# A change to a kernel

A Trainium2 kernel in Tile. Each change is traced through the code before it is run; then its result is given, and at the end why.

## The inputs

From the reference program:

~~~python
D_MODEL = 1024
BATCH = 1
SEQ = 1024
DEPTH = 2
DEC_BATCH = 8
DEC_SEQ = 1
PAST_LEN = 8192
PAGE_SIZE = 128
HEAD_DIM = 64
MIX_W = D_MODEL
GROUP_W = MIX_W // 4
N_NSA_HEADS = GROUP_W // HEAD_DIM
N_NSA_KV = 1
NSA_G = N_NSA_HEADS // N_NSA_KV
L_CMP = 32
L_SLC = 64
N_SEL = 16
WINDOW = 512
CMP_HID = 4 * HEAD_DIM
Q_BLOCK = 64
N_HG_HEADS = GROUP_W // HEAD_DIM
HG_DK = HEAD_DIM
HG_DV = HEAD_DIM
HG_CHUNK = 64
POOL_SIZES = (2, 4, 8, 16)
POOL_CH = GROUP_W // len(POOL_SIZES)
POOL_BUF = max(POOL_SIZES) - 1
N_MEM = 256
N_MEM_HEADS = 4
MEM_HD = GROUP_W // N_MEM_HEADS
ROPE_THETA = 10000.0
EPS = 1e-6
IN_WIDTHS = (N_NSA_HEADS * HEAD_DIM, 6 * N_NSA_KV * HEAD_DIM, 3 * N_NSA_HEADS,
             GROUP_W, GROUP_W, GROUP_W, GROUP_W, GROUP_W, MIX_W)
IN_W = sum(IN_WIDTHS)
kernel_name = 'hybrid_nsa_hgrn2_pool_memory_decode_step'
~~~

The reference program's inputs, by name, type and shape:

~~~text
x_prompt: float32 [1, 1024, 1024]
x_sample: float32 [8, 1, 1024]
mem_prompt: float32 [1, 256, 1024]
cache_nsa: float32 [2, 640, 128, 4, 1, 64]
cache_nsa_win: float32 [2, 8, 512, 2, 1, 64]
state_hgrn: float32 [2, 8, 4, 64, 64]
state_pool: float32 [2, 8, 15, 256]
cache_mem: float32 [2, 8, 256, 2, 4, 64]
page_table: int32 [8, 64]
norm_g: float32 [2, 1024]
w_in: float32 [2, 1024, 2956]
w_out: float32 [2, 1024, 1024]
nsa_qn: float32 [2, 64]
nsa_kn: float32 [2, 3, 64]
cmp_pe: float32 [2, 2, 32, 64]
cmp_w1: float32 [2, 2, 2048, 256]
cmp_w2: float32 [2, 2, 256, 64]
hg_lb: float32 [2, 256]
hg_on: float32 [2, 256]
pool_w: float32 [2, 4, 64, 64]
pool_scale: float32 [2, 256]
mem_norm: float32 [2, 1024]
w_mem_kv: float32 [2, 1024, 512]
mem_qn: float32 [2, 64]
mem_kn: float32 [2, 64]
~~~

## The kernel

This version passes the check below. Parts that the changes do not touch are left out, as marked.

~~~python
import math
import numpy as np
import concourse.bass as bass
import concourse.tile as tile
from concourse import mybir
from concourse.bass import ds
F32 = mybir.dt.float32
F32R = mybir.dt.float32r
BF = mybir.dt.bfloat16
I32 = mybir.dt.int32
U32 = mybir.dt.uint32
U8 = mybir.dt.uint8
# ... lines 13 to 16 left out
PSUM = bass.MemoryType.PSUM
DRAM = bass.MemoryType.DRAM
D = 1024
T = 1024
# ... lines 21 to 33 left out
def _const_array():
    cols = {}
    parts = []
    at = 0
    def put(name, a):
# ... lines 39 to 42 left out
        cols[name] = (at, a.shape[1])
# ... lines 44 to 49 left out
    n = np.arange(32)
    put("vcmp", (t >= 31))
    inv = (10000.0 ** (-np.arange(32, dtype=np.float64) / 32)).astype(np.float32)
    pos = np.concatenate([t, np.full((128, 1), 8192)], 1).astype(np.float32)
    ang = (pos[:, :, None] * inv[None, None, :]).astype(np.float64)
    b32 = np.arange(32) // 4
    put("g4", b32[:, None] == np.arange(8)[None, :])
    put("moff", np.where(b32[:, None] == np.arange(8)[None, :], 0.0, NEG))
    put("iota64", np.tile(np.arange(64), (8, 1)))
    put("tok2", (2 * (i % 64))[:, None])
    put("i32", (i % 32)[:, None])
    put("bd16", np.repeat(np.eye(8), 16, 1))
    w = np.array([[2, 8], [4, 16]])[i // 64]
    put("invw", 1.0 / w)
    cnt = np.minimum(w[:, :, None], np.arange(16)[None, None, :] + 1)
    put("invc", (1.0 / cnt).reshape(128, -1))
    put("bones", (i[:, None] // 64) == (i[None, :] // 64))
    at1 = at
    put("mcmp", np.where(32 * n[None, None, :] + 31 <= t[:, :, None], 0.0, NEG).reshape(128, -1))
    put("cos", np.cos(ang).reshape(128, -1))
    put("sin", np.sin(ang).reshape(128, -1))
    for lv in LEVELS:
        same = (i[:, None] // (2 * lv)) == (i[None, :] // (2 * lv))
        put(f"lev{lv}", same & (i[:, None] % (2 * lv) < lv) & (i[None, :] % (2 * lv) >= lv))
    put("mdiag", np.where(i[None, :] <= i[:, None], 0.0, NEG))
    put("mfar", np.where(i[None, :] > i[:, None], 0.0, NEG))
    return np.concatenate(parts, 1), cols, at1
CONST, COLS, NCONST = _const_array()
class Lane:
    def __init__(self, pool, pre, alias=None, own=None, **tags):
        self.pool, self.pre, self.alias, self.own, self.tags = pool, pre, alias or {}, own or {}, tags
        self.at, self.use = {}, {}
    def __call__(self, tag):
        tag = self.alias.get(tag, tag)
        if tag == "h" and hasattr(self, "x"):
            return self.x("x")
        if tag in self.own:
# ... lines 87 to 92 stand in the diff
class Net:
    def __init__(self, tc, nc, a):
        self.tc, self.nc, self.a = tc, nc, a
        self.n = 0
    def mm3(self, out, lh, ll, rh, rl, first, last):
        mm = self.nc.tensor.matmul
        mm(out, lh, rh, start=first, stop=False)
        mm(out, lh, rl, start=False, stop=False)
        mm(out, ll, rh, start=False, stop=last)
    def c(self, name):
        o, n = COLS[name]
        return self.cst[:, o:o + n]
    def cc(self, pool, name):
        o, n = COLS[name]
        t = pool.tile([128, n], F32, name=name, bufs=1)
        self.nc.sync.dma_start(t, self.a["cst"][:, o:o + n])
        return t
    def split(self, hi, lo, src, scale=None, hi_eng="act", lo_eng="pool"):
        nc = self.nc
        if hi_eng == "act":
            if scale is None:
                nc.scalar.copy(hi, src)
            else:
                nc.scalar.mul(hi, src, scale)
        elif scale is None:
            nc.vector.tensor_copy(hi, src)
        else:
            nc.vector.tensor_scalar(hi, src, scale, None, op0=OP.mult)
        e = nc.gpsimd if lo_eng == "pool" else nc.vector
        if scale is None:
            e.tensor_tensor(lo, src, hi.bitcast(F32), op=OP.subtract)
        else:
            nc.vector.scalar_tensor_tensor(lo, src, scale, hi.bitcast(F32), op0=OP.mult, op1=OP.subtract)
    def rsqrt(self, y, x, pool, tag="rs"):
        nc = self.nc
        p, n = x.shape[0], x.shape[1]
        it = pool.tile([128, n], I32, name=f"{tag}i", tag=f"{tag}i")[:p]
        tt = pool.tile([128, n], F32, name=f"{tag}t", tag=f"{tag}t")[:p]
        nc.vector.tensor_scalar(it, x.bitcast(I32), 1, None, op0=OP.logical_shift_right)
        nc.vector.tensor_scalar(y.bitcast(I32), it, -1.0, float(0x5F3759DF), op0=OP.mult, op1=OP.add)
        for _ in range(3):
# ... lines 134 to 136 left out
    def setup(self, ctx):
        tc, nc, a = self.tc, self.nc, self.a
        self.cp = ctx.enter_context(tc.tile_pool(name="const", bufs=1))
# ... lines 140 to 145 left out
        self.lev = {lv: self.cp.tile([128, 128], U8, name=f"levm{lv}") for lv in LEVELS}
        self.half = self.cp.tile([128, 1], F32, name="half")
        nc.vector.memset(self.half, 0.5)
# ... lines 149 to 155 left out
        self.qmd = self.dp.tile([128, 9, 256], F32, name="qmd")
        self.qkvd = self.dp.tile([128, 9, 640], F32, name="qkvd")
        self.gtd = self.dp.tile([NB, 4, 3], F32, name="gtd")
        self.kvd = self.dp.tile([T, 128], F32, name="kvd")
        self.hgd = self.dp.tile([4, 128, TT], F32, name="hgd")
        self.hvd = self.dp.tile([128, 9, 256], F32, name="hvd")
        self.mkvd = self.dp.tile([128, 2, 512], F32, name="mkvd")
        self.od = self.dp.tile([8, 128, TT], F32, name="od")
        self.kctd = self.dp.tile([L, NB, 64, 256], F32, name="kctd")
        self.vcd = self.dp.tile([L, 16, 128, 64], F32, name="vcd")
        self.zero = self.cp.tile([128, 1], F32, name="zero")
        nc.gpsimd.memset(self.zero, 0.0)
        self.phase = 0
    def late_setup(self, tp):
        nc, a = self.nc, self.a
        nc.vector.tensor_copy(self.identr, self.ident)
        nc.vector.tensor_copy(self.mdiag, self.cc(tp, "mdiag"))
        nc.vector.tensor_copy(self.mfar, self.cc(tp, "mfar"))
        for lv in LEVELS:
            nc.vector.tensor_copy(self.lev[lv], self.cc(tp, f"lev{lv}"))
        nc.sync.dma_start(self.pts, a["page_table"].rearrange("(o b) p -> o (b p)", o=1))
        pf = tp.tile([1, NB * PAGES], F32, name="pf")
        nc.vector.tensor_copy(pf, self.pts)
        ps = self.psT()
        nc.tensor.matmul(ps, self.ones[0:1], pf, start=True, stop=True)
        pv = ps.rearrange("p (g j two) -> p g j two", j=4, two=2)[:, :, 2:4]
        for l in range(L):
            off = tp.tile([128, 1], F32, name="off")
            nc.vector.tensor_scalar(off, self.c("tok2"), 0.5, float(l * NPHYS * 64), op0=OP.mult, op1=OP.add)
            for e in range(2):
                hs = slice(e * 64, e * 64 + 64)
                nc.vector.tensor_scalar(self.idxc[hs, l].rearrange("p (g j) -> p g j", j=2), pv[hs, :, :, e], 64.0, off[hs],
                                        op0=OP.mult, op1=OP.add)
    def psS(self):
        return self.lane("s")
    def psT(self):
# ... lines 192 to 197 stand in the diff
        return [i for i in self.nc.cur_bb.bb.instructions[i0:] if i.engine == ET.PE]
    def after(self, x):
        from contextlib import nullcontext
        k = min(int(x * len(self.steps)), len(self.steps)) - 1
        return self.tc.issue_after(self.steps[k]) if k >= 0 else nullcontext()
    def tr(self, out, in_):
        self.nc.tensor.transpose(out, in_, self.ident[:in_.shape[0], :in_.shape[0]])
    def xsrc(self, l, i):
        a = self.a
        if l == 0:
            return (a["x_prompt"][0, i * 128:(i + 1) * 128] if i < NT else a["x_sample"][:, 0])
        return self.x1[i * 128:min((i + 1) * 128, TT)]
    def norm_T(self, x, p, gB, xp, hTh, hTl, col):
        nc = self.nc
        h = xp.tile([128, D], F32, name="h")
        st = xp.tile([128, 4], F32, name="xst")
        nc.scalar.activation(h[:p], x[:p], AF.Square, accum_out=st[:p, 0:1])
        nc.vector.tensor_scalar(st[:p, 1:2], st[:p, 0:1], 1.0 / D, EPS, op0=OP.mult, op1=OP.add)
        self.rsqrt(st[:p, 2:3], st[:p, 1:2], xp)
        nc.vector.scalar_tensor_tensor(h[:p], x[:p], st[:p, 2:3], gB[:p], op0=OP.mult, op1=OP.mult)
        for g in range(2):
            ps = self.psT()
            pv = ps.rearrange("p (k t) -> p k t", t=128)[:, :, :p]
            for k in range(4):
                self.tr(pv[:, k], h[:p, (g * 4 + k) * 128:(g * 4 + k + 1) * 128])
            hi = hTh[:, g * 4:g * 4 + 4, col:col + p]
            nc.scalar.copy(hi, pv)
            nc.vector.tensor_tensor(hTl[:, g * 4:g * 4 + 4, col:col + p], pv, hi.bitcast(F32), op=OP.subtract)
    def alloc_hT(self, l, hp):
        nc, a = self.nc, self.a
        self.hTh = hp.tile([128, KT, TT], F32R, name="hTh")
        self.hTl = hp.tile([128, KT, TT], F32R, name="hTl")
        self.hS = hp.tile([128, KT, 40], F32R, name="hS")
        nc.vector.tensor_copy(self.hS.rearrange("p k c -> p (k c)"), self.zero.to_broadcast([128, KT * 40]))
    def norm_tile(self, l, i, x, gB, xp):
        nc = self.nc
# ... lines 234 to 249 left out
    def tokmajor(self, w, n, i, pieces, out, xp, lo_out=False):
        nc = self.nc
        mm = nc.tensor.matmul
        if not isinstance(w[0], list):
            w = [[x[:, k] for k in range(KT)] for x in w]
        ps = self.psA()
# ... lines 256 to 271 left out
    def stageA1(self, l, wp, xp):
# ... lines 273 to 277 left out
        for g in range(3):
# ... lines 279 to 281 left out
            for i in range(3 * g, 3 * g + 3):
                for c in range(2):
                    o = qkv[:128 if i < NT else NB, i - 3 * g, c * 326:c * 326 + 326]
                    ps = self.tokmajor(w2[c], 326, i, self.htok(i), o, xp)
                    if ps is not None:
# ... lines 287 to 291 left out
        for kind, c0 in (("hv", 1164), ("qm", 1676)):
            w = self.load_w(wp, w_in[:, c0:c0 + 256], 256, cap=326, lo_eng="dve")
            for i in range(NT + 1):
# ... lines 295 to 297 left out
                if ps is not None:
# ... lines 299 to 304 left out
    def stageA2(self, l, mts, wp, xp, **kw):
        nc = self.nc
        w_in = self.a["w_in"][l]
        for n, m in enumerate(mts, 1 if self.steps else 0):
            c0, (kind, j) = self.MT[m]
            w = self.load_w(wp, w_in[:, c0:c0 + 128], 128, **kw)
            for c in range(3):
                ps = self.lane("x" if self.steps and 3 * n + c >= 9 and (3 * n + c) % 2 else "a")[:, :344]
# ... lines 313 to 325 left out
    def headnorm(self, x, gain, pool, tag):
# ... lines 327 to 329 left out
        st = pool.tile([128, 3, h], F32, name=f"{tag}st")[:p]
        nc.vector.tensor_tensor(sq, x, x, op=OP.mult)
        nc.vector.tensor_reduce(st[:, 0], sq, axis=AX.X, op=OP.add)
# ... lines 333 to 335 left out
        if gain is not None:
            g = gain.unsqueeze(1).to_broadcast([p, h, 64]) if len(gain.shape) == 2 else gain
            nc.vector.tensor_tensor(x, x, g, op=OP.mult)
    def post_qkv(self, l, qkv, g, xp):
# ... lines 340 to 349 left out
        nc.vector.tensor_reduce(stq[:, :, 0:4], sq, axis=AX.X, op=OP.add)
        nc.vector.tensor_tensor(sq[:, :, 0:3], k3, k3, op=OP.mult)
        nc.vector.tensor_reduce(stq[:, :, 4:7], sq[:, :, 0:3], axis=AX.X, op=OP.add)
# ... lines 353 to 355 left out
        for (x, h0, h, gain) in ((q4, 0, 4, self.qn), (k3, 4, 3, self.kn)):
            gb = gain.unsqueeze(1).to_broadcast([128, 3, h, 64])
            nc.vector.tensor_tensor(x, x, rv[:, :, h0:h0 + h].unsqueeze(3).to_broadcast([128, 3, h, 64]), op=OP.mult)
            nc.vector.tensor_tensor(x, x, gb, op=OP.mult)
            t1 = xp.tile([128, 3, 4, 32], F32, name="rp1", bufs=1)[:, :, :h]
            t2 = xp.tile([128, 3, 4, 32], F32, name="rp2", bufs=1)[:, :, :h]
            cs = self.cos[:, ts].unsqueeze(2).to_broadcast([128, 3, h, 32])
            sn = self.sin[:, ts].unsqueeze(2).to_broadcast([128, 3, h, 32])
            x1, x2 = x[:, :, :, 0:32], x[:, :, :, 32:64]
            t3 = xp.tile([128, 3, 4, 32], F32, name="rp3", bufs=1)[:, :, :h]
            nc.vector.tensor_tensor(t1, x1, cs, op=OP.mult)
            nc.vector.tensor_tensor(t2, x2, sn, op=OP.mult)
            nc.vector.tensor_tensor(t3, x2, cs, op=OP.mult)
            nc.vector.tensor_tensor(x2, x1, sn, op=OP.mult)
            nc.vector.tensor_tensor(x1, t1, t2, op=OP.subtract)
            nc.vector.tensor_tensor(x2, x2, t3, op=OP.add)
        for i in range(3 * g, 3 * g + 3):
            if i < NT:
                nc.sync.dma_start(a["o_nsa_p"][l, 0, i * 128:(i + 1) * 128].rearrange("t c o d -> t (c o d)"),
                                  qkv[:, i - 3 * g, 256:512])
                nc.sync.dma_start(self.kvd[i * 128:(i + 1) * 128], qkv[:, i - 3 * g, 256:384])
                if i >= 4:
                    nc.sync.dma_start(a["o_win_p"][l, 0, (i - 4) * 128:(i - 3) * 128].rearrange("t c o d -> t (c o d)"),
                                      qkv[:, i - 3 * g, 512:640])
            else:
                nc.sync.dma_start(a["o_nsa_s"][l, :, 0].rearrange("b c o d -> b (c o d)"), qkv[:NB, i - 3 * g, 256:512])
                nc.sync.dma_start(a["o_win_s"][l, :, WIN - 1].rearrange("b c o d -> b (c o d)"), qkv[:NB, i - 3 * g, 512:640])
            nc.sync.dma_start(self.qkvd[:, i], qkv[:, i - 3 * g, 0:640])
    def sm_unit(self, S, out, nm, sm):
        self.nc.scalar.activation(out, S, AF.Exp, bias=nm, accum_out=sm)
    def stageC(self, l, cp, rb):
        nc = self.nc
        xp, self.cxp, self.cxn = cp["s"], [cp[f"X{n}"] for n in range(3)], 0
        R = [self.cload(l, 0, g, cp["R"], rb) for g in range(4)]
        W = self.cweights(l, cp)
        X = self.ctrans(R)
        hid = None
# ... lines 393 to 401 stand in the diff
            hid, X = new, nx
        self.ctail(l, 15, hid, W, xp)
    def cpe(self, l, wp):
        nc, a = self.nc, self.a
        pe = wp.tile([16, 2, 2, 64], F32, name="pe")
        peT = wp.tile([128, 2, 16], F32, name="peT")
        for t in range(2):
            for o in range(2):
                nc.sync.dma_start(pe[:, t, o], a["cmp_pe"][l, t].rearrange("(q two) d -> two q d", two=2)[o if t == 0 else 1 - o])
        ps = self.psT()
        for t in range(2):
            self.tr(ps[:, t * 16:t * 16 + 16], pe[:, t].rearrange("q o d -> q (o d)"))
        nc.vector.tensor_copy(peT.rearrange("p t q -> p (t q)"), ps[:, :32])
        return peT
    def cw2(self, l, xp, w2f):
        nc, a = self.nc, self.a
        w2 = xp.tile([128, 2, 2, 2, 64], F32R, name="w2", bufs=1)
        w2h, w2l = w2[:, :, :, 0], w2[:, :, :, 1]
        w2f = w2f.rearrange("p (t k d) -> p t k d", t=2, k=2)
        nc.sync.dma_start(w2f, a["cmp_w2"][l].rearrange("t (k p) d -> p t k d", p=128))
        self.split(w2h, w2l, w2f, 0.5)
        return w2
    def cweights(self, l, cp):
        nc, a = self.nc, self.a
        w1 = [[[cp[f"w{t}"].tile([128, 8, 256], F32R, name=f"w1{p}{t}{c}") for p in "hl"] for c in range(2)] for t in range(2)]
        for t in range(2):
            src = a["cmp_w1"][l, t].rearrange("(q two d) h -> two d q h", two=2, d=64)
            for c in range(2):
                x = 2
                tag = f"X{'hl'[c]}{x}"
                wf = cp[f"X{x}"].tile([128, 8, 256], F32, name=f"st{tag}", tag=tag, bufs=1)
                for o in range(2):
                    nc.sync.dma_start(wf[o * 64:o * 64 + 64], src[o if t == 0 else 1 - o][:, 8 * c:8 * c + 8])
                for h in range(2):
                    hs = slice(4 * h, 4 * h + 4)
                    self.split(w1[t][c][0][:, hs], w1[t][c][1][:, hs], wf[:, hs], lo_eng=("dve", "pool")[c])
        w2 = self.cw2(l, cp["s"], cp["s"].tile([128, 256], F32, name="xs", bufs=2))
        return w1, None, w2, None, self.cbias
    def cload(self, l, u, g, xp, rb):
        nc, a = self.nc, self.a
        parts = []
        for h in range(2):
            n = 6 if h == 0 or u is None else 8
            R = xp.tile([128, 2, n, 64], F32, name=f"R{n}", tag=f"R{n}", bufs=rb if u is not None else 2)
            c1 = n // 2
            dst = R.rearrange("p a (t s) d -> p a t s d", s=c1)[:, :, :, 0:2].rearrange("p a t s d -> p a t (s d)")
            if n == 8:
                at = (u * 4 + g) * 2
                rows = a["cache_nsa"].rearrange("l p (t two) c o d -> (l p t) (two c o d)", two=2)
                for j in range(2):
                    nc.gpsimd.indirect_dma_start(R[:, j].rearrange("p c d -> p (c d)"), None, rows,
                                                 bass.IndirectOffsetOnAxis(ap=self.idxc[:, l, at + j:at + j + 1], axis=0))
            else:
                if u is not None:
                    at = u * 32 + g * 8
                    pages = []
                    for e, a0, an in ((ET.SP, 0, 2), (ET.Activation, 2, 2)):
                        _, p = nc.values_load_multi_w_load_instructions(
# ... lines 460 to 462 left out
                for j in range(4):
                    if u is not None:
# ... lines 465 to 474 left out
    def ctrans(self, Rs):
        nc = self.nc
        X = []
        for t in range(2):
# ... lines 479 to 481 left out
            X.append([pool.tile([128, 16, 128], F32R, name=f"X{p}{n}", bufs=1) for p in "hl"])
        for g, R in enumerate(Rs):
            for t in range(2):
                ps = self.psT()
# ... lines 486 to 488 left out
                hi = X[t][0][:, :, g * 32:g * 32 + 32]
                lo = X[t][1][:, :, g * 32:g * 32 + 32]
                nc.scalar.copy(hi, pv)
                nc.vector.tensor_tensor(lo, pv, hi.bitcast(F32), op=OP.subtract)
        return X
    def cmm(self, X, W, t):
        ps = self.lane("h")
        for q in range(16):
            w = W[0][t][q // 8]
            self.mm3(ps[:, :256], X[0][:, q], X[1][:, q], w[0][:, q % 8], w[1][:, q % 8], q == 0, q == 15)
        return ps
    def csilu(self, hid, n, bB, xp):
# ... lines 501 to 503 left out
        for t in range(2):
            xs = xp.tile([128, 256], F32, name="xs", bufs=2)
            th = xp.tile([128, 256], F32, name="xth", bufs=2)
            if bB is None:
# ... lines 508 to 512 left out
            ps = self.psT()
# ... lines 514 to 519 left out
    def cout(self, hh, hl, n, W):
        w2 = W[2]
        w2h, w2l = w2[:, :, :, 0], w2[:, :, :, 1]
        pk = self.lane("h")
# ... lines 524 to 532 left out
    def ctail(self, l, u, hid, W, xp):
        nc = self.nc
        hh, hl = self.csilu(hid, 128, W[4], xp)
        pk = self.cout(hh, hl, 128, W)
# ... lines 537 to 543 left out
    def cprompt(self, l, wp, xp, other):
# ... lines 545 to 547 left out
        R = self.cload(l, None, 0, xp, 1)
        hid = []
        for t in range(2):
            X = xp.tile([128, 16, 33], F32, name="Xp")
            nc.vector.tensor_copy(X[:, :, 32], peT[:, t])
            ps = self.psT()
            for pr in range(4):
                self.tr(ps[:, pr * 128:pr * 128 + 128], R[pr][t].rearrange("p s d -> p (s d)"))
            nc.vector.tensor_tensor(X[:, :, :32], ps.rearrange("p (b r) -> p r b", r=16),
                                    peT[:, t].unsqueeze(2).to_broadcast([128, 16, 32]), op=OP.add)
            w1 = a["cmp_w1"][l, t].rearrange("(q two d) h -> two d q h", two=2, d=64)
            hp = self.lane("h")
            for c in range(4):
# ... lines 561 to 563 left out
                for q in range(4):
                    nc.tensor.matmul(hp[:33, :256], X[:, 4 * c + q], wf[:, q], start=c + q == 0, stop=c == 3 and q == 3)
                for _ in range([0, 2, 4, 6].count(4 * t + c)):
                    next(other, None)
            hs = xp.tile([33, 256], F32, name="phs")
            nc.vector.tensor_copy(hs, hp[:33, :256])
            hid.append(hs)
            pb = self.psT()
            nc.tensor.matmul(pb[:, :256], self.ones[32:33], hs[32:33], start=True, stop=True)
# ... lines 573 to 576 left out
        for e in range(2):
            hs = slice(e * 64, e * 64 + 64)
            nc.scalar.copy(self.Kc[0:64, e, 0], pk[:64, :32])
            nc.scalar.copy(self.Kc[64:128, e, 0], pk[:64, :32])
            nc.vector.tensor_tensor(self.Kc[hs, e, 1], pk[:64, :32], self.Kc[0:64, e, 0].bitcast(F32), op=OP.subtract)
# ... lines 582 to 589 left out
    def nsa_prompt(self, l, pp, wk, other):
# ... lines 591 to 598 left out
        for i in range(NT):
# ... lines 600 to 602 left out
            for hp in range(2):
# ... lines 604 to 606 left out
                for _ in range([0, 1, 1, 2, 2, 3, 3, 4, 4, 5, 5, 6, 7, 8, 9, 10].count(2 * i + hp)):
                    next(other, None)
    def nsa_prep(self, i, KV, mcmp, wk):
# ... lines 610 to 613 left out
        QS = wk.tile([128, 4, 128], F32R, name="QS")
        tok = slice(i * 128, i * 128 + 128)
        ps = self.psT()
# ... lines 617 to 636 left out
        cp = self.psT()[:, :256].rearrange("p (h s n) -> p h s n", s=2, n=32)
# ... lines 638 to 643 left out
        nc.vector.tensor_reduce(cm, Pc, axis=AX.X, op=OP.max)
        nc.vector.tensor_tensor(Pc, Pc, cm.unsqueeze(2).to_broadcast(bc), op=OP.subtract)
        nc.scalar.activation(Pc, Pc, AF.Exp)
        nc.vector.tensor_reduce(cm, Pc, axis=AX.X, op=OP.add)
# ... lines 648 to 654 left out
    def nsa_unit(self, i, hp, QS, KV, Pc, wk, oT):
# ... lines 656 to 663 left out
        st = wk.tile([128, 4, 4, 2], F32, name="nst")
        nm, sm, ex, wg = [st[:, r, :, :C] for r in range(4)]
        chunks = []
        for e in range(2):
            h = 2 * hp + e
            for br in range(2):
                n = nw if br else nk
                c1 = n if C == 1 else (384 if br else 512)
                for c, (c0, m) in enumerate(((0, c1), (c1, n - c1))[:C]):
# ... lines 673 to 682 left out
                    nc.vector.tensor_reduce(one(nm), S, axis=AX.X, op=OP.max, negate=True)
# ... lines 684 to 693 left out
        else:
            bc = tot.unsqueeze(2).to_broadcast([128, 4, 2])
            nc.vector.tensor_reduce(tot, nm, axis=AX.X, op=OP.min)
# ... lines 697 to 699 left out
            nc.vector.tensor_reduce(tot, sm, axis=AX.X, op=OP.add)
# ... lines 701 to 711 left out
        O = self.psA()
        last = len(jobs) - 1
        for g in range(0, len(jobs), 2):
            pair = jobs[g:g + 2]
            ps = self.psT()
            for j, (c0, _) in enumerate(pair):
                for e in range(2):
                    src = Pc[:, 2 * hp + e] if c0 is None else Pt[:, e, c0:c0 + 128]
# ... lines 720 to 722 left out
            n = 256 * len(pair)
            nc.scalar.copy(ph[:, :n], ps[:, :n])
            nc.vector.tensor_tensor(pl[:, :n], ps[:, :n], ph[:, :n].bitcast(F32), op=OP.subtract)
            for j, (_, V) in enumerate(pair):
# ... lines 727 to 736 left out
    def sample_prep(self, l, pp, sp):
# ... lines 738 to 745 left out
        ps = self.psT()
# ... lines 747 to 757 left out
        for (b0, n) in ((0, 8),):
            nm = f"{b0}_{n}"
            r = 4 * n
            QM = t(f"QM{nm}", [128, n // 2, r])
            nc.gpsimd.memset(QM, 0.0)
            for e in range(2):
                x = QM[e * 64:e * 64 + 64]
                x = bass.AP(tensor=x.tensor, offset=x.offset + 4 * e, ap=[x.ap[0], [r + 8, n // 2], [1, 4]])
                nc.vector.tensor_copy(x, qT[:, b0 + e:b0 + n:2])
            QS = t(f"sQS{nm}", [128, n // 2, 32 + r], F32R)
# ... lines 768 to 774 left out
    def s_softmax(self, S, P, br, sp):
        nc = self.nc
        st = sp.tile([32, 4], F32, name=f"sst{br}")[:S.shape[0]]
        nc.vector.tensor_reduce(st[:, 1:2], S, axis=AX.X, op=OP.max, negate=True)
# ... lines 779 to 782 left out
    def s_pv(self, P, ks, V, sc, sp, new=None):
# ... lines 784 to 786 left out
        ps = self.psT()
        at = 0
        for c, k in enumerate(ks):
            self.tr(ps[:k, c * 32:c * 32 + 32], P[:, at:at + k])
            at += k
        if new is not None:
# ... lines 793 to 799 left out
        O = self.psA()
        for c, k in enumerate(ks):
            nc.tensor.matmul(O[:32], PT[:k, c], V(c), start=c == 0, stop=c == nch - 1)
        pn = ps[:32, 448:512]
        if new is not None:
            nc.tensor.matmul(pn, pnT, new, start=True, stop=True)
# ... lines 806 to 809 left out
        nc.vector.tensor_reduce(x, t.rearrange("p b d -> p d b"), axis=AX.X, op=OP.add)
        if new is not None:
            nc.vector.tensor_tensor(x, pn, x, op=OP.add)
        nc.vector.scalar_tensor_tensor(self.s_R, x, sc, self.s_R, op0=OP.mult, op1=OP.add)
    def s_tokens(self, K, V, ks, br, grp, sp):
# ... lines 815 to 818 left out
        _, QS, gT, vn = self.s_grp[grp]
        Ss = sp.tile([r, n + nb], F32, name=f"Ss{br}")
        pn = self.psA()
# ... lines 822 to 825 left out
        Sg = [self.psS() for _ in cs]
        for p in range(nb // 2):
            for S, (c0, m) in zip(Sg, cs):
                ln = sum(m)
                kh, kl = [sp.tile([128, 512], F32R, name=f"kt{x}", tag=f"kt{x}", bufs=2) for x in "hl"]
                ps = self.psT()
                for e in range(2):
                    at = 0
                    for c, k in enumerate(m):
# ... lines 835 to 852 left out
        st = self.s_softmax(Ss, Ss, br, sp)
        nc.vector.tensor_tensor(st[:, 3:4], st[:, 3:4], gT[:, br:br + 1], op=OP.mult)
        self.s_pv(Ss, ks, V, st[:, 3:4], sp, vn[:, br - 1])
    def sample_window(self, l, sp):
        W = sp.tile([128, NB, 4, 128], F32, name="W")
        for b in range(NB):
            self.nc.sync.dma_start(W[:, b], self.a["cache_nsa_win"][l, b].rearrange("(c p) k o d -> p c (k o d)", p=128))
        self.s_tokens(lambda b, c: W[:, b, c, 0:64], lambda c: W[:, :, c, 64:], [128] * 4, 2, (0, NB), sp)
    def sample_select(self, l, grp, sp):
# ... lines 862 to 865 left out
        QM, _, gT, _ = self.s_grp[grp]
# ... lines 867 to 870 left out
        for q, h in enumerate("hl"):
# ... lines 872 to 877 left out
        st = self.s_softmax(S[:r, :256], Pc, "c", sp)
        nc.vector.tensor_scalar(Pc, Pc, st[:, 3:4], None, op0=OP.mult)
        im = self.psA()
        mm(im[:nb, :256], self.c("g4")[:r, :nb], Pc, start=True, stop=True)
        imp = sp.tile([nb, 128], F32, name="imp")
        nc.vector.tensor_reduce(imp, im[:nb, :256].rearrange("p (n two) -> p n two", two=2), axis=AX.X, op=OP.add)
# ... lines 884 to 905 left out
        for c in range(2):
# ... lines 907 to 911 left out
            nc.vector.tensor_reduce(hf[:, 2, cs], oh, axis=AX.X, op=OP.add)
# ... lines 913 to 916 left out
        ip = self.psA()
# ... lines 918 to 923 left out
        for e in range(4):
            hs = slice(e * 32, e * 32 + 32)
            nc.vector.tensor_scalar(idx[hs].rearrange("p (b s) -> p b s", s=3), iv[hs, :, 0:3, e], 32.0, off[hs], op0=OP.mult, op1=OP.add)
        nc.vector.tensor_copy(num, ip[0:1, :16 * nb])
        rows = a["cache_nsa"].rearrange("l p (t two) c o d -> (l p t) (two c o d)", two=2)
        half = a["cache_nsa"][l].rearrange("p (h t two) c o d -> (p h) t two (c o d)", h=2, two=2)
        G = sp.tile([128, nb, 3, 2, 256], F32, name="G")
        H = sp.tile([96, nb, 2, 128], F32, name="H")
        for b in range(nb):
            for s in range(3):
                nc.gpsimd.indirect_dma_start(G[:, b, s].rearrange("p y c -> p (y c)"), None, rows,
                                             bass.IndirectOffsetOnAxis(ap=idx[:, 3 * b + s:3 * b + s + 1], axis=0))
            _, blks = nc.values_load_multi_w_load_instructions(
                num[0:1, 16 * b + 12:16 * b + 15], engines=[ET.SP], min_val=0, max_val=2 * NPHYS - 1,
                skip_runtime_bounds_check_because="twice a page table entry, plus 0 or 1")
            for e in range(3):
                nc.sync.dma_start(H[e * 32:e * 32 + 32, b], half[ds(blks[e], 1), :, :, 128:256].rearrange("o t y c -> (o t) y c"))
        self.s_pv(Pc, [128, 128], lambda c: Vc[:, c::2], gT[:, 0:1], sp)
        self.s_tokens(lambda b, c: G[:, b, c // 2, c % 2, 128:192] if c < 6 else H[:, b, c % 2, 0:64],
                      lambda c: G[:, :, c // 2, c % 2, 192:] if c < 6 else H[:, :, c % 2, 64:], [128] * 6 + [96] * 2, 1, grp, sp)
    def sample_out(self, sp):
        nc = self.nc
        ps = self.psT()
        self.tr(ps[:64, :32], self.s_R)
        ov = ps[:64, :32].rearrange("p (b h) -> p h b", h=4)
        oy = sp.tile([128, 2, NB], F32, name="oy")
# ... lines 950 to 968 left out
    def others(self, l, mp, mw):
        yield from self.mem_attn(l, mp, mw)
        yield from self.pool_group(l, mp, mw)
    def mem_attn(self, l, mp, wk):
# ... lines 973 to 977 left out
        for i in range(2):
            kv = wk.tile([128, 512], F32, name="mkv", bufs=1)
            nc.sync.dma_start(kv, self.mkvd[:, i])
            ps = self.psT()
# ... lines 982 to 985 left out
            for e in range(2):
                src = pk[e * 64:e * 64 + 64]
                own, oth = slice(e * 64, e * 64 + 64), slice(64 - e * 64, 128 - e * 64)
                nc.scalar.copy(MK[own, e::2, sl], src)
                nc.scalar.copy(MK[oth, e::2, sl], src)
                for hs in (own, oth):
                    nc.vector.tensor_tensor(ML[hs, e::2, sl], src, MK[own, e::2, sl].bitcast(F32), op=OP.subtract)
# ... lines 993 to 995 left out
        for ip in range(4):
            QM = wk.tile([128, 4, 256], F32R, name="QMm", bufs=1)
            for j in range(2):
# ... lines 999 to 1001 left out
                ps = self.psT()
# ... lines 1003 to 1017 left out
    def mem_unit(self, h, e, QM, MK, ML, MV, wk, oT):
        nc = self.nc
        mm = nc.tensor.matmul
        half = slice(e * 64, e * 64 + 64)
# ... lines 1022 to 1027 left out
        st = wk.tile([128, 4, 2], F32, name="mst")
        nc.vector.tensor_reduce(st[:, 1], sv, axis=AX.X, op=OP.max, negate=True)
# ... lines 1030 to 1034 left out
        ps = self.psT()
# ... lines 1036 to 1041 left out
        nc.vector.tensor_tensor(pl, ps, ph.bitcast(F32), op=OP.subtract)
        O = self.psA()
        for k in range(2):
            for x in (ph, pl):
                mm(O[:, :256], MV[:, k, h], x[:, k * 256:k * 256 + 256], start=k == 0 and x is ph, stop=k == 1 and x is pl)
        t1 = wk.tile([64, 256], F32, name="mfold", bufs=1)
        nc.scalar.copy(t1, O[64:128, :256])
        nc.vector.tensor_tensor(oT[half], O[0:64, :256], t1, op=OP.add)
    def mem_sample(self, l, wk):
# ... lines 1051 to 1054 left out
        nc.sync.dma_start(qB, bass.AP(tensor=qs.tensor, offset=qs.offset, ap=[[0, 128], [9 * 256, NB], [1, 256]]))
        V = wk.tile([128, NB, 2, 256], F32, name="msV", bufs=1)
        ST = wk.tile([128, 2, NB, 4], F32, name="msST", bufs=1)
        for b in range(NB):
# ... lines 1059 to 1062 left out
            nc.vector.tensor_reduce(ST[:, :, b], K.rearrange("p c (h d) -> p c h d", d=64), axis=AX.X, op=OP.add)
        S = self.psT()
        for c in range(2):
            self.tr(S[:32, c * 128:c * 128 + 128], ST[:, c].rearrange("p b h -> p (b h)"))
        st = wk.tile([32, 4], F32, name="msst")
        P = wk.tile([32, 256], F32, name="msP")
        nc.vector.tensor_reduce(st[:, 1:2], S[:32, :256], axis=AX.X, op=OP.max, negate=True)
# ... lines 1070 to 1072 left out
        pt = self.psT()
# ... lines 1074 to 1077 left out
        O = self.psA()
# ... lines 1079 to 1085 left out
        oy = wk.tile([128, 2, NB], F32, name="msoy")
# ... lines 1087 to 1089 left out
    def hgrn(self, l, pp, wk, nb=1):
# ... lines 1091 to 1103 left out
        ps = self.psT()
# ... lines 1105 to 1110 left out
    def hgrn_par(self, l, pp):
# ... lines 1112 to 1123 left out
        nc.scalar.activation(v(2), v(1), AF.Ln, scale=0.5, bias=self.half)
# ... lines 1125 to 1129 left out
    def hgrn_gates(self, l, pp):
# ... lines 1131 to 1141 left out
        ln = lambda x: nc.scalar.activation(x, x, AF.Ln, scale=0.5, bias=self.half)
# ... lines 1143 to 1157 left out
    def hgrn_pair(self, l, hp, gB, oS, wk, nb):
        nc, a = self.nc, self.a
        NC = 4
        H = T // NC
        S = None
        for c in range(NC):
            t1 = lambda n: wk.tile([128, H], F32, name=n, bufs=nb)
            q, f, k, G = t1("hq"), t1("hf"), t1("hk"), t1("hG")
            for x, src in ((f, self.hgd[hp]), (k, self.hgd[2 + hp]), (q, self.hfd[hp])):
                nc.sync.dma_start(x, src[:, c * H:c * H + H])
# ... lines 1168 to 1175 left out
            for b in range(0, NT // NC, 2):
                gen = self.hgrn_blocks(l, hp, b, c * H, q, k, G, G3, EGl, hv, S, gB, wk)
# ... lines 1178 to 1186 left out
    def hgrn_sample(self, l, hp, oS, wk, nb):
# ... lines 1188 to 1195 left out
        for e in range(2):
            hs = slice(e * 64, e * 64 + 64)
            h = 2 * hp + e
            nc.sync.dma_start(s0[hs], a["state_hgrn"][l, :, h].rearrange("b d v -> d b v"))
            nc.sync.dma_start(vb[hs], self.hvd[:NB, NT, h * 64:h * 64 + 64].unsqueeze(0).to_broadcast([64, NB, 64]))
# ... lines 1201 to 1207 left out
        po = self.psA()
# ... lines 1209 to 1213 left out
    def hgrn_blocks(self, l, hp, b, t0_, q, k, G, G3, EGl, hv, S0, gB, wk):
# ... lines 1215 to 1228 left out
        ps = self.psT()
        for j in range(2):
            self.tr(ps[:, j * 128:j * 128 + 128], D3[:, j])
        kt = t1("hkt")
        nc.scalar.copy(kt, ps[:, :N])
        kv = self.psA()
        for j in range(2):
            for e in range(2):
                mm(kv[e * 64:e * 64 + 64, j * 64:j * 64 + 64], kt[:, j * 128 + e * 64:j * 128 + e * 64 + 64],
                   hv[:, b + j, e * 64:e * 64 + 64], start=True, stop=True)
        S = [S0]
        for j in range(2):
            x = self.hst.pop(0)
            self.hst.append(x)
            for e in range(2):
                es = slice(e * 64, e * 64 + 64)
                if S[j] is None:
                    nc.vector.tensor_copy(x[es, es], kv[es, j * 64:j * 64 + 64])
                else:
                    nc.vector.scalar_tensor_tensor(x[es, es], S[j][es, es], EGl[es, b + j:b + j + 1],
                                                   kv[es, j * 64:j * 64 + 64], op0=OP.mult, op1=OP.add)
            S.append(x)
        yield S[2]
        def decayed(lv):
            E = t1("hE", 4)
            x = t1("hKQ", 5)
            v4 = lambda x: x.rearrange("p (b two t) -> p b two t", two=2, t=lv)
            g4, e4 = v4(G[:, sl]), v4(E)
            nb = N // (2 * lv)
            an = g4[:, :, 0, lv - 1:lv].to_broadcast([128, nb, 2 * lv])
            nc.vector.tensor_tensor(E.rearrange("p (b t) -> p b t", t=2 * lv), G[:, sl].rearrange("p (b t) -> p b t", t=2 * lv),
                                    an, op=OP.subtract)
            nc.scalar.activation(e4[:, :, 0], e4[:, :, 0], AF.Exp, scale=-1.0)
            nc.scalar.activation(e4[:, :, 1], e4[:, :, 1], AF.Exp)
            nc.gpsimd.tensor_tensor(v4(x)[:, :, 0], v4(k[:, sl])[:, :, 0], e4[:, :, 0], op=OP.mult)
            nc.gpsimd.tensor_tensor(v4(x)[:, :, 1], v4(q[:, sl])[:, :, 1], e4[:, :, 1], op=OP.mult)
# ... lines 1265 to 1280 stand in the diff
        AT = [wk.tile([128, 2, 128], F32, name="hAT") for _ in range(2)]
# ... lines 1282 to 1292 stand in the diff
                for m in range(2):
                    nc.vector.copy_predicated(AT[e], self.lev[LEVELS[g * 2 + m]].unsqueeze(1).to_broadcast([128, 2, 128]),
                                              ps[e][:, m * 256:m * 256 + 256].rearrange("p (j t) -> p j t", j=2))
        ot = wk.tile([128, 2, 2, 64], F32, name="ot")
        O = self.psA()[:, :256].rearrange("p (j e v) -> p j e v", j=2, e=2)
        for j in range(2):
            if S[j] is not None:
                mm(O[:, j].rearrange("p e v -> p (e v)"), qG[:, j * 128:j * 128 + 128], S[j], start=True, stop=False)
            for e in range(2):
                mm(O[:, j, e], AT[e][:, j], hv[:, b + j, e * 64:e * 64 + 64], start=S[j] is None, stop=S[j] is None or e == 1)
        nc.scalar.copy(ot, O)
        yield
        x = ot.rearrange("p j e d -> p (j e) d")
        sq = wk.tile([128, 4, 64], F32, name="hosq", bufs=1)
        st = wk.tile([128, 3, 4], F32, name="host")
        nc.gpsimd.tensor_tensor(sq, x, x, op=OP.mult)
        nc.vector.tensor_reduce(st[:, 0], sq, axis=AX.X, op=OP.add)
        nc.vector.tensor_scalar(st[:, 1], st[:, 0], 1.0 / 64, EPS, op0=OP.mult, op1=OP.add)
        self.rsqrt(st[:, 2], st[:, 1], wk, "hors")
        nc.vector.tensor_tensor(x, x, st[:, 2].unsqueeze(2).to_broadcast([128, 4, 64]), op=OP.mult)
        gv = gB[:, hp * 128:hp * 128 + 128].unsqueeze(1).to_broadcast([128, 2, 128])
        xj = ot.rearrange("p j e d -> p j (e d)")
        nc.gpsimd.tensor_tensor(xj, xj, gv, op=OP.mult)
        ps = self.psT()
        for j in range(2):
            self.tr(ps[:, j * 128:j * 128 + 128], xj[:, j])
        oc = t1("hoc")
        nc.scalar.copy(oc, ps[:, :N])
        self.oput(2 + hp, t0_ + b * 128, N, oc)
    def pool_group(self, l, mp, mw):
        nc, a = self.nc, self.a
        mm = nc.tensor.matmul
        big = lambda tag, pool=mp: pool.tile([128, T], F32, name=f"p{tag}", tag=tag, bufs=1)
        small = lambda n, shape: mp.tile(shape, F32, name=n, bufs=1)
        nc.sync.dma_start(a["o_pool_s"][l, :, 0:14], a["state_pool"][l, :, 1:15])
        sb = mw.tile([120, 256], F32, name="spb", tag="qmt", bufs=1)
        nc.sync.dma_start(sb, a["state_pool"][l].rearrange("b r c -> (b r) c"))
# ... lines 1330 to 1332 left out
        for j in range(2):
            W = mw.tile([128, 128], F32, name="pw", tag="moT")
            nc.gpsimd.memset(W, 0.0)
            for e in range(2):
                nc.sync.dma_start(W[e * 64:e * 64 + 64, e * 64:e * 64 + 64], a["pool_w"][l, 2 * j + e])
            u = big("QMm", mw)
# ... lines 1339 to 1366 left out
            ps = self.psT()
# ... lines 1368 to 1370 left out
            ut = mw.tile([16, 256], F32, name="put", tag="mfold", bufs=1)
# ... lines 1372 to 1378 left out
            for e in range(2):
                n = (2, 4, 8, 16)[2 * j + e] - 1
                hs = slice(e * 64, e * 64 + 64)
                nc.vector.tensor_reduce(ss[hs], sv[hs, :, 15 - n:15], axis=AX.X, op=OP.add)
            nc.vector.tensor_tensor(ss, ss, us, op=OP.add)
            nc.vector.scalar_tensor_tensor(ds_, ss, iw, us, op0=OP.mult, op1=OP.subtract)
            for c0, x in ((0, dl[:, 0:512]), (512, dl[:, 512:]), (T, ds_)):
                n = x.shape[1]
                pa = self.psA()
                mm(pa[:, :n], W, x, start=True, stop=True)
                oc = mw.tile([128, 512], F32, name="poc", tag="mP")[:, :n]
# ... lines 1390 to 1396 left out
        self.oy = []
# ... lines 1398 to 1409 left out
        o = yp.tile([128, KT, 128], F32, name="oo", bufs=1)
        z = yp.tile([128, KT, 128], F32, name="oz", bufs=1)
# ... lines 1412 to 1422 left out
    def osamp(self, l, xp):
# ... lines 1424 to 1435 left out
        self.sps = [self.psA() for _ in range(2)]
# ... lines 1437 to 1487 left out
    def run(self, stages="", layers=(0, 1)):
# ... lines 1489 to 1491 left out
        bank = lambda st, name: pool(st, f"p{name}", space=PSUM)
# ... lines 1493 to 1495 left out
        with ExitStack() as ctx:
            self.setup(ctx)
            for l in layers:
# ... lines 1499 to 1501 left out
                with ExitStack() as st:
                    begin(f"A{l}")
                    self.lane = Lane(bank(st, "a"), "a", t=(512, 2), a=(512, 4))
                    wp, xp = pool(st, "aw", 2), pool(st, "ax", 2)
                    with tc.tile_pool(name="an", bufs=2, reuse_waits="tile") as np_:
# ... lines 1507 to 1523 left out
                    with tc.tile_pool(name="mk", bufs=1, reuse_waits="tile") as mp:
# ... lines 1525 to 1529 left out
                            x = xp.tile([128, D], F32, name="qkv")
                            nc.sync.dma_start(x, a["mem_prompt"][0, i * 128:i * 128 + 128])
                            self.norm_T(x, 128, gB, xp, self.mTh, self.mTl, i * 128)
                        self.stageA1(l, wp, xp)
                        self.mem_kv(l, mp, wp, xp)
                        self.steps = []
                        self.prio(0.5)
                        ap = pool(st, "a2", side="right")
                        self.stageA2(l, range(1), ap, ap, cap=128, parts=4)
                with ExitStack() as st:
                    begin(f"P2{l}")
                    f = Lane(bank(st, "f"), "f", a=(512, 1), x=(512, 1))
                    m = Lane(bank(st, "m"), "m", s=(512, 2), t=(512, 3), a=(512, 1))
                    m.x = f
                    wp, xp = pool(st, "fw", 2), pool(st, "fx", 2)
                    self.lane = m
                    mp, mw, np_ = pool(st, "mem"), pool(st, "mw", 2), pool(st, "nsa", side="right")
                    self.prio(-0.5)
                    self.lane, self.steps = f, []
                    self.stageA2(l, range(1, 2), wp, xp, cap=128, parts=1, lo_eng="pool")
                    self.prio(0)
                    self.lane = m
                    i0 = len(nc.cur_bb.bb.instructions)
                    other = self.others(l, mp, mw)
                    with ExitStack() as s2:
                        self.cprompt(l, pool(s2, "cpw"), pool(s2, "cpx", 2), other)
                    nw = pool(st, "nw", 2, side="right")
                    self.nsa_prompt(l, np_, nw, other)
                    self.steps = self.lane_pe(i0)
                    self.prio(1.5)
                    self.lane = f
                    self.stageA2(l, range(2, 14), wp, xp, cap=128, parts=1)
                    for b in range(NB):
                        nc.sync.dma_start(a["o_win_s"][l, b, 0:WIN - 1].rearrange("w c o d -> w (c o d)"),
                                          a["cache_nsa_win"][l, b, 1:WIN].rearrange("w c o d -> w (c o d)"))
                hps.close()
                ns = pool(lps, "ns", side="right")
# ... lines 1567 to 1575 stand in the diff
                    i0 = len(nc.cur_bb.bb.instructions)
                    with ExitStack() as s2:
                        self.sample_prep(l, ns, pool(s2, "pl"))
                    with ExitStack() as s2:
                        self.hgrn_gates(l, pool(s2, "hp"))
                    with ExitStack() as s2:
                        self.hgrn(l, pool(s2, "hg"), pool(s2, "hw", 2))
                    with ExitStack() as s2:
                        self.sample_window(l, pool(s2, "sw"))
                    with ExitStack() as s2:
                        self.mem_sample(l, pool(s2, "ms", 2))
                    self.prio(1)
                    self.lane = c
                    for u in self.stageC(l, cp, 4):
                        c.use = dict(t=1) if u == 15 else {}
                with ExitStack() as st:
                    begin(f"O{l}")
                    mt = [bank(st, f"mt{j}") for j in range(2)]
                    o = Lane(bank(st, "o"), "o", a=(512, 2))
                    mt.append(bank(st, "mt2"))
                    m = Lane(bank(st, "m"), "m", own=dict(t=mt), a=(512, 1), s=(512, 2))
                    op = {k: pool(st, f"o{k}", 2 if k in "xy" else 1) for k in ('wA', 'f', 'y', 'wB', 'ss', 'x')}
                    self.prio(-0.5)
                    self.ostart(l, [op["wA"], op["wB"]], op["x"], op["y"], op["f"])
                    self.prio(1)
                    self.lane = o
                    self.stageO(l, op["x"], op["y"])
                    self.lane = m
                    self.prio(0)
                    self.sample_select(l, (0, NB), op["ss"])
                    self.sample_out(op["ss"])
                    self.prio(2)
                    self.oend(l, op["x"])
                lps.close()
_INS = ['x_prompt', 'x_sample', 'mem_prompt', 'cache_nsa', 'cache_nsa_win', 'state_hgrn', 'state_pool', 'cache_mem',
        'page_table', 'norm_g', 'w_in', 'w_out', 'nsa_qn', 'nsa_kn', 'cmp_pe', 'cmp_w1', 'cmp_w2', 'hg_lb', 'hg_on',
        'pool_w', 'pool_scale', 'mem_norm', 'w_mem_kv', 'mem_qn', 'mem_kn']
_OUTS = [('y_p', (1, T, D)), ('y_s', (NB, 1, D)), ('o_nsa_p', (L, 1, T, 4, 1, 64)), ('o_win_p', (L, 1, WIN, 2, 1, 64)),
         ('o_hgrn_p', (L, 1, 4, 64, 64)), ('o_pool_p', (L, 1, 15, 256)), ('o_mem_p', (L, 1, 256, 2, 4, 64)),
         ('o_nsa_s', (L, NB, 1, 4, 1, 64)), ('o_win_s', (L, NB, WIN, 2, 1, 64)), ('o_hgrn_s', (L, NB, 4, 64, 64)),
         ('o_pool_s', (L, NB, 15, 256))]
def kernel(**inputs):
    import concourse.bacc as bacc
    from concourse.bass_utils import run_bass_kernel_spmd
    nc = bacc.Bacc("TRN2", target_bir_lowering=False, num_devices=1)
    arrays, aps = {}, {}
    given = {n: np.ascontiguousarray(np.asarray(inputs[n])) for n in _INS}
# ... lines 1623 to 1626 left out
    for i, (name, shape) in enumerate(_OUTS):
# ... lines 1628 to 1631 left out
    return tuple(r.results[0][f"out_{i}_dram"] for i in range(len(_OUTS)))
~~~

## The check

Each version is built for the chip and then run in the instruction-level simulator with its race detector on. The run must end, and the outputs must be finite and agree with the reference within bounds. A version can fail by a data race, a semaphore race, a deadlock, NaN or inf, wrong values, a read of memory that it has not written, or a refusal by the build. The simulator fills memory that was never written with NaN and refuses most reads of bytes that still belong to an earlier tile. Tile gives a tile its slot at its first write; tiles of one tag take their slots in the order in which the code first writes them, while other ready work may be reordered; a deadlock over slots is found when the kernel is built.

## Change 1, to the kernel above

~~~diff
--- before.py
+++ after.py
@@ -87,6 +87,8 @@
             ps = self.own[tag][:self.use.get(tag)]
             self.at[tag] = self.at.get(tag, -1) + 1
             pool, cols, bufs = ps[self.at[tag] % len(ps)], 512, 1
+            if isinstance(pool, bass.AP):
+                return pool
         else:
             pool, (cols, bufs) = self.pool, self.tags[tag]
         return pool.tile([128, cols], F32, name=f"{self.pre}{tag}", tag=f"{self.pre}{tag}", bufs=bufs)
@@ -192,6 +194,8 @@
         return self.lane("t")
     def psA(self):
         return self.lane("a")
+    def psW(self):
+        return self.lane.pair
     def prio(self, x):
         self.tc.cur_priority = int(self.phase * 10_000_000 + x * 1_000_000)
     def lane_pe(self, i0):
@@ -393,9 +397,9 @@
         for u in range(16):
             yield u
             R = [self.cload(l, u + 1, g, cp["R"], rb) for g in range(4)] if u < 15 else None
-            new = [self.cmm(X[0], W, 0)]
             if u:
                 self.ctail(l, u - 1, hid, W, xp)
+            new = [self.cmm(X[0], W, 0)]
             if R:
                 nx = self.ctrans(R)
             new.append(self.cmm(X[1], W, 1))
@@ -1265,16 +1269,17 @@
             return x
         half = (slice(0, 64), slice(64, 128))
         cT = self.c("causT").unsqueeze(1).to_broadcast([128, 2, 128])
-        bv = [self.psA()[:, :256].rearrange("p (j t) -> p j t", j=2) for _ in range(2)]
-        for e, hs in enumerate(half):
-            for j in range(2):
+        w = self.psW()
+        bv = [w[:, e * 512:e * 512 + 256].rearrange("p (j t) -> p j t", j=2) for e in range(2)]
+        for j in range(2):
+            for e, hs in enumerate(half):
                 t0 = (b + j) * 128
                 mm(bv[e][:, j], k[hs, t0:t0 + 128], q[hs, t0:t0 + 128], start=True, stop=True)
         for lv in (64, 32, 16):
             x = decayed(lv)
-            for e, hs in enumerate(half):
-                for j in range(2):
-                    for p in range(0, 128, 2 * lv):
+            for j in range(2):
+                for p in range(0, 128, 2 * lv):
+                    for e, hs in enumerate(half):
                         a0 = j * 128 + p
                         mm(bv[e][p:p + lv, j, p + lv:p + 2 * lv], x[hs, a0:a0 + lv], x[hs, a0 + lv:a0 + 2 * lv],
                            start=True, stop=True)
@@ -1282,11 +1287,12 @@
         for e in range(2):
             nc.vector.tensor_tensor(AT[e], bv[e], cT, op=OP.mult)
         for g in range(2):
-            ps = [self.psT() for _ in range(2)]
+            w = self.psW()
+            ps = [w[:, e * 512:e * 512 + 512] for e in range(2)]
             for m in range(2):
                 x = decayed(LEVELS[g * 2 + m])
-                for e, hs in enumerate(half):
-                    for j in range(2):
+                for j in range(2):
+                    for e, hs in enumerate(half):
                         xj = x[hs, j * 128:j * 128 + 128]
                         mm(ps[e][:, m * 256 + j * 128:m * 256 + j * 128 + 128], xj, xj, start=True, stop=True)
             for e in range(2):
@@ -1567,9 +1573,12 @@
                 with ExitStack() as st:
                     begin(f"P3{l}")
                     bk = [bank(st, f"c{n}") for n in range(5)]
-                    c = Lane(None, "c", {"a": "h"}, own=dict(t=[bk[0], bk[1], bk[3]], h=[bk[2], bk[4]]))
-                    c.use = dict(t=2, h=1)
-                    m = Lane(bank(st, "m"), "m", {"s": "a"}, t=(512, 2), a=(512, 1))
+                    H = bk[2].tile([128, 2, 256], F32, name="ch")
+                    c = Lane(None, "c", {"a": "h"}, own=dict(t=[bk[0], bk[1], bk[3], bk[4]], h=[H[:, 0], H[:, 1]]))
+                    c.use = dict(t=2)
+                    pair = bank(st, "mw").tile([128, 2, 512], F32, name="mw")
+                    m = Lane(bank(st, "m"), "m", {"s": "a"}, own=dict(t=[pair[:, 0], pair[:, 1]]), a=(512, 1))
+                    m.pair = pair.rearrange("p e c -> p (e c)")
                     cp = {n: pool(st, f"c{n}", 2 if n == "s" else 1) for n in ('w0', 'R', 'X2', 'w1', 'X0', 'X1', 's')}
                     self.lane = m
                     self.prio(0)
~~~

### Trace

1. The diff, hunk by hunk.
 - `Lane.__call__`: an `own` entry that is a `bass.AP` is returned directly, with no new tile.
 - `psW()` returns `self.lane.pair`.
 - `stageC`: `cmm(X[0], W, 0)` moves behind `ctail(l, u - 1, ...)`.
 - `hgrn_blocks`, `bv`: two `psA()` tiles become columns 0:256 and 512:768 of `pair`. The e loop becomes innermost.
 - `hgrn_blocks`, g loop: two `psT()` tiles become the two 512-column halves of `pair`. e is innermost.
 - P3 set-up: `H` [128,2,256] in `bk[2]`. Lane c gets `t` over bk 0,1,3,4 and `h` over `H[:,0]`, `H[:,1]`. `pair` is [128,2,512]. Lane m's `t` is the halves of `pair`, and `a` stays at one buffer.

2. PSUM space. c0, c1, c3 and c4 hold one [128,512] fp32 tile each, 4 banks. `H` is 2*256*4 = 2048 bytes, one bank. `pair` is 4096 bytes, two banks. m's `a` is one. Total 4+1+2+1 = 8 banks. Before it was 5+2+1 = 8. It fits, and half e of `pair` is exactly one bank.

3. Names and shapes. `m.pair` is set before `self.lane = m`, and `hgrn` runs under m, so `psW` finds it. For m, `self.use.get("t")` is None and the slice `[:None]` keeps both entries. For c, `use = dict(t=2)` leaves `h` with both halves from the start. A sliced tile is an AP, as code such as `x.tensor`, `x.offset` on a slice of `QM` also relies on. In phase O, `own=dict(t=mt)` holds pools, so the old branch is taken.

4. Are the `h` halves overwritten while live? They are now fixed buffers, so program order decides. Calls by number: u=0: cmm0 -> H0, cmm1 -> H1. u=1: `ctail(0)` runs `csilu` on hid = [H0, H1], then `pk` is call 2 -> H0, cmm0 is call 3 -> H1, cmm1 is call 4 -> H0. `csilu` returns `hh, hl` before `cout` is called, and `cout(self, hh, hl, n, W)` is not given `hid`. So H0 and H1 have been consumed by the time `pk` and cmm0 are written. `pk` is consumed inside `ctail`, before cmm1 writes H0.

5. Middle and last trips. u=2: hid = [H1, H0], `pk` call 5 -> H1, cmm0 -> H0, cmm1 -> H1. Three calls a trip alternate the parity. u=15: `ctail(14)`, two cmm groups, then `ctail(15)` with no writer behind it but its own `pk`. With the old order, cmm0 of u=1 would have hit H0 before `csilu` read it; the moved line closes that.

6. Accumulation bits in the shared bank. The Trainium skill's PSUM page says `first_mm` clears bits over the whole 2 KiB bank, so could cmm1's start at q == 0 break cmm0's sum? Only if the groups are open together. cmm0's 48 matmuls, from q == 0 to q == 15, all precede cmm1's in the code. Tile keeps same-bank TensorE instructions of one tensor in queue order, and H is one tensor. Matmuls complete in program order. cmm1's start clears bits, not the data of hid[0], which stays readable. `cout` falls between closed groups in the same way.

7. Bank collisions in H. cmm0 writes one half while ACT or DVE may still read `pk` in the other, in the same bank. Both halves are one tensor, and same-bank accesses of two engines within a tensor are serialised, disjoint columns included. `csilu`'s reads of `hid` fall under the same rule.

8. Does `pk` fit in 256 columns? Lines 524 to 532 are left out. `cprompt` reads `pk[:64, :32]`. For n = 128 the stored shapes (64 rows by 128 keys, 128 rows by 64) would take 192 columns if packed. The actual columns are not printed, so this stays open.

9. Could the move close a cycle of slots? X tiles rotate over three pools: at u, nx[0] takes the free one, nx[1] the one of X[0], so its evacuation waits for cmm0. cmm0 now waits for `cout`, which waits for `csilu` and its `psT`. Those `psT` tiles are first written before those of `ctrans(R)` in the code, as before the change, and need only earlier transposes evacuated. None of these needs nx[1]. The R tiles (4 slots) wait only for earlier transposes. The chain ends. At u=15 there is no `ctrans`, and `t=1` serves only the two tails.

10. m's `t` as fixed halves. A user keeping a `psT` result over two more `psT` calls, or over a `psW`, would now lose it. In `hgrn_blocks`, `ps` -> `kt` is copied at once, and the last `ps` -> `oc` too. `s_tokens` takes one `psT` per p for its kt tiles, but its evacuation lines are left out. `s_pv` keeps `ps` for `pn`, with no further `psT` printed until `pn` is added. `mem_sample` reads `S` by `tensor_reduce` with `op=OP.max`, then takes `pt`, the other half.

11. Generators. `hgrn_blocks` yields at `yield S[2]` and after `nc.scalar.copy(ot, O)`. The printed stretch from `w = self.psW()` for `bv` through the copy_predicated of g=1 has no yield, so another block cannot come between a `pair` write and its read.

12. `bv` values. The base matmul writes all 128x128 of each (e, j) before the lv loop replaces sub-blocks with start=True. First trip lv=64: p=0, rows 0:64, columns 64:128. Last lv=16: p = 0,32,64,96, rows p:p+16, legal starts. Interleaving e changes no order within one bank. No unwritten element of `bv` is read: cT multiplies [128,2,128], all written. For g, m in 0,1 and j in 0,1 fill 512 columns in each half before any read.

13. Row tiles. e=0 uses rows 0:64 and e=1 rows 64:128, now back to back. The Trainium skill's PSUM page has different row tiles in one bank and quadrant raising a collision. Here e=0 writes only bank 0 of `pair`, e=1 only bank 1. Between `bv` and g=0, and between g=0 and g=1, each bank is read by DVE, and the next write waits for that read, so an e=1 stream never meets other matmuls in its bank. The earlier `psT` users of both halves are likewise read before reuse.

14. `AT` reads: `tensor_tensor(AT[e], bv[e], cT)` has one PSUM input and one in SBUF, legal. copy_predicated reads one PSUM slice and an SBUF mask. Operands stay inside one bank each.

15. Weighing. No certain fault appears. The riskiest access is cmm0 writing a half of `H` beside `pk` and the previous `hid`; it is closed by `ctail` now standing before `new = [self.cmm(X[0], W, 0)]`, with same-bank serialisation inside the one tensor. What remains is the unseen width of `pk` and the unseen `psT` lifetimes, which would show as an out-of-bounds access or wrong values. The forecast is that the version passes.

Verdict before the run: it passes the check (chance of passing: 82 in 100).

### Result

The version passed the check.

## Why change 1 passed

A near version deadlocked:

~~~text
DeadlockException: Deadlock detected!
Tile mt_8197 (needed by I-8198, InstMatmult from kernel.py::211) is waiting for a slot of tag 'mb' of pool 'pm' (bufs=1); all of that tag's slots are held by ma_8164.
Tile oa_13234 (needed by I-13235, InstMatmult from kernel.py::104) is waiting for a slot of tag 'oa' (without tag= or offset=, a tile's tag is its name) of pool 'po' (bufs=2); all of that tag's slots are held by oa_13170, oa_13196.
Tile oo_13351 (needed by I-13353, InstDMACopy from kernel.py::1421) is waiting for a slot of tag 'oo' (without tag= or offset=, a tile's tag is its name) of pool 'oy' (bufs=1); all of that tag's slots are held by oo_13287.
[cut]
~~~

From that version to this one (the hunks that bear on the fault; 2 others are left out):

~~~diff
--- before.py
+++ after.py
@@ -88,12 +88,9 @@
             self.at[tag] = self.at.get(tag, -1) + 1
             pool, cols, bufs = ps[self.at[tag] % len(ps)], 512, 1
-            if isinstance(pool, tuple):
-                return pool[0].tile([128, 1024], F32, name=f"{self.pre}w", tag=f"{self.pre}w", bufs=1)[:, :512]
             if isinstance(pool, bass.AP):
                 return pool
         else:
             pool, (cols, bufs) = self.pool, self.tags[tag]
-        g = tag if pool is self.pool else "b"
-        return pool.tile([128, cols], F32, name=f"{self.pre}{tag}", tag=f"{self.pre}{g}", bufs=bufs)
+        return pool.tile([128, cols], F32, name=f"{self.pre}{tag}", tag=f"{self.pre}{tag}", bufs=bufs)
 class Net:
     def __init__(self, tc, nc, a):
@@ -401,7 +398,7 @@
             yield u
             R = [self.cload(l, u + 1, g, cp["R"], rb) for g in range(4)] if u < 15 else None
-            new = [self.cmm(X[0], W, 0)]
             if u:
                 self.ctail(l, u - 1, hid, W, xp)
+            new = [self.cmm(X[0], W, 0)]
             if R:
                 nx = self.ctrans(R)
@@ -1580,8 +1577,7 @@
                     c = Lane(None, "c", {"a": "h"}, own=dict(t=[bk[0], bk[1], bk[3], bk[4]], h=[H[:, 0], H[:, 1]]))
                     c.use = dict(t=2)
-                    pair = bank(st, "mw")
-                    ma = bank(st, "m")
-                    m = Lane(None, "m", {"s": "a"}, own=dict(t=[ma, (pair,)], a=[ma]))
-                    m.pair = pair
+                    pair = bank(st, "mw").tile([128, 2, 512], F32, name="mw")
+                    m = Lane(bank(st, "m"), "m", {"s": "a"}, own=dict(t=[pair[:, 0], pair[:, 1]]), a=(512, 1))
+                    m.pair = pair.rearrange("p e c -> p (e c)")
                     cp = {n: pool(st, f"c{n}", 2 if n == "s" else 1) for n in ('w0', 'R', 'X2', 'w1', 'X0', 'X1', 's')}
                     self.lane = m
~~~

The place that could most easily have broken is `H`: two fixed halves replace rotating tiles, so only code order keeps `hid` intact. Calls at u=1 run `pk` -> H[:, 0], cmm0 -> H[:, 1], cmm1 -> H[:, 0], all after `csilu` has read both halves, because `ctail` now stands before `new = [self.cmm(X[0], W, 0)]`. The near version had the old order with the same `H`; cmm0 of u=1 would have overwritten H[:, 0] before `csilu` read it (not run, since no program was built).

Its message shows a different danger. There `own=dict(t=[ma, (pair,)], a=[ma])` and the tag rule `g = ... "b"` put some of the `t` tiles of m and all of its `a` tiles on one slot, tag 'mb', bufs=1. The message says that `mt_8197`, first written at a matmul, waits for it while `ma_8164` holds it. The likely place is `s_tokens`: `Sg` comes from `psS`, aliased to `a`, and serves every `p` trip, while each trip takes a `psT`. The second or third such `psT` falls on `ma`, and `Sg` is released only after the last trip.

The passing version gives `a=(512, 1)` its own tag and bank, and `t` the halves of `pair`, which ask for no slot. The rule comes from the message and from Tile's slot rule: a tile of a full tag waits until the holder's last access. The `oa` and `oo` waits are likely consequences.

On a chip. No chip run of this version is shown, and a pass in the simulator leaves that open.

The trace in hindsight. The forecast was right. Steps 4 and 5 decided it: three `h` calls a trip, with `ctail` moved ahead of cmm0. Recounted: 8 banks before and after, 48 matmuls per group, u=2 giving `pk` -> H1, cmm0 -> H0, cmm1 -> H1. The trace never asked whether an `a` tile held over later `psT` calls could starve them, the near version's failure; separate storage for `t` and `a` answers it. Step 9's rotation of X over three pools rests on left-out lines and does not say so. Steps 8 and 10 rest openly on left-out lines, and the pass settles both doubts for the simulator: the width of `pk`, and the lifetimes of `psT` results in the halves of `pair`.

To carry over. When rotating PSUM tiles become fixed halves, number the calls of a trip and check that each half's last reader stands before its next writer. When two lane tags are merged onto one slot, look for a tile of one tag that stays live across a later request for the other.
